# First-tile row staging buffer in the input projection and the early load of the second activation tile

A Trainium2 kernel in raw Bass, reviewed for correctness before it was run.

## The reference

~~~python
import jax, jax.numpy as jnp
from jax import lax
import numpy as np
D_MODEL = 1024
BATCH = 1
SEQ = 2048
DEPTH = 1
DEC_BATCH = 1
DEC_SEQ = 1024
PAST_LEN = 128
MIX_WIDTH = D_MODEL
A_HEADS = 4
A_HEAD_DIM = MIX_WIDTH // 8
A_WIDTH = A_HEADS * A_HEAD_DIM
B_GROUPS = 4
B_GROUP_DIM = MIX_WIDTH // 8
B_WIDTH = B_GROUPS * B_GROUP_DIM
POOL_WINDOWS = (2, 4, 8, 16)
D_FF = ((8 * D_MODEL // 3 + 255) // 256) * 256
EPS = 1e-6
kernel_name = 'hybrid_fourier_pool_encoder'
def rmsnorm(x, g):
    xf = x.astype(jnp.float32)
    r = lax.rsqrt(jnp.mean(xf * xf, axis=-1, keepdims=True) + EPS)
    return (xf * r * g.astype(jnp.float32)).astype(x.dtype)
def fourier_mix(za, w_a):
    f = jnp.fft.fftn(za.astype(jnp.float32), axes=(1, 3), norm='ortho').real
    f = f.astype(za.dtype)
    return jnp.einsum('bshc,hcd->bshd', f, w_a)
def centred_mean(u, k):
    s = u.shape[1]
    cs = jnp.concatenate([jnp.zeros_like(u[:, :1]), jnp.cumsum(u, axis=1)], axis=1)
    t = jnp.arange(s)
    lo = jnp.clip(t - k // 2, 0, s)
    hi = jnp.clip(t + k // 2, 0, s)
    sums = jnp.take(cs, hi, axis=1) - jnp.take(cs, lo, axis=1)
    cnt = (hi - lo).astype(jnp.float32)
    return sums / cnt[None, :, None]
def pool_mix(zb, w_b, scale_b):
    zf = zb.astype(jnp.float32)
    pooled = jnp.stack([centred_mean(zf[:, :, g], POOL_WINDOWS[g]) for g in range(B_GROUPS)], axis=2)
    d = (pooled - zf).astype(zb.dtype)
    y = jnp.einsum('bsgc,gcd->bsgd', d, w_b)
    return y * scale_b.reshape(B_GROUPS, B_GROUP_DIM)
def encoder_layer(x, norm1_g, w_in, w_fourier, w_pool, pool_scale, w_out, norm2_g, w_gate, w_up, w_down):
    b, s, _ = x.shape
    h = rmsnorm(x, norm1_g)
    z = h @ w_in
    za = z[..., :A_WIDTH].reshape(b, s, A_HEADS, A_HEAD_DIM)
    zb = z[..., A_WIDTH:].reshape(b, s, B_GROUPS, B_GROUP_DIM)
    ya = fourier_mix(za, w_fourier).reshape(b, s, A_WIDTH)
    yb = pool_mix(zb, w_pool, pool_scale).reshape(b, s, B_WIDTH)
    x = x + jnp.concatenate([ya, yb], axis=-1) @ w_out
    h = rmsnorm(x, norm2_g)
    x = x + (jax.nn.silu(h @ w_gate) * (h @ w_up)) @ w_down
    return x
def trunk(x, norm1_g, w_in, w_fourier, w_pool, pool_scale, w_out, norm2_g, w_gate, w_up, w_down, normf_g):
    for l in range(DEPTH):
        x = encoder_layer(x, norm1_g[l], w_in[l], w_fourier[l], w_pool[l], pool_scale[l], w_out[l],
                          norm2_g[l], w_gate[l], w_up[l], w_down[l])
    return rmsnorm(x, normf_g)
def setup_inputs(seed: int = 0) -> dict:
    key = jax.random.key(seed)
    ks = jax.random.split(key, 16)
    f32 = jnp.float32
    def nrm(k, shape, fan_in):
        return jax.random.normal(k, shape, f32) * (fan_in ** -0.5)
    return {
        'x_prompt': jax.random.normal(ks[0], (BATCH, SEQ, D_MODEL), f32),
        'x_sample': jax.random.normal(ks[1], (DEC_BATCH, DEC_SEQ, D_MODEL), f32),
        'norm1_g': 1.0 + 0.02 * jax.random.normal(ks[2], (DEPTH, D_MODEL), f32),
        'w_in': nrm(ks[3], (DEPTH, D_MODEL, MIX_WIDTH), D_MODEL),
        'w_fourier': nrm(ks[4], (DEPTH, A_HEADS, A_HEAD_DIM, A_HEAD_DIM), A_HEAD_DIM),
        'w_pool': nrm(ks[5], (DEPTH, B_GROUPS, B_GROUP_DIM, B_GROUP_DIM), B_GROUP_DIM),
        'pool_scale': 1.0 + 0.02 * jax.random.normal(ks[6], (DEPTH, B_WIDTH), f32),
        'w_out': nrm(ks[7], (DEPTH, MIX_WIDTH, D_MODEL), MIX_WIDTH),
        'norm2_g': 1.0 + 0.02 * jax.random.normal(ks[8], (DEPTH, D_MODEL), f32),
        'w_gate': nrm(ks[9], (DEPTH, D_MODEL, D_FF), D_MODEL),
        'w_up': nrm(ks[10], (DEPTH, D_MODEL, D_FF), D_MODEL),
        'w_down': nrm(ks[11], (DEPTH, D_FF, D_MODEL), D_FF),
        'normf_g': 1.0 + 0.02 * jax.random.normal(ks[12], (D_MODEL,), f32),
    }
def reference(x_prompt, x_sample, norm1_g, w_in, w_fourier, w_pool, pool_scale, w_out, norm2_g, w_gate, w_up, w_down, normf_g):
    y_prompt = trunk(x_prompt, norm1_g, w_in, w_fourier, w_pool, pool_scale, w_out, norm2_g, w_gate, w_up, w_down, normf_g)
    y_sample = trunk(x_sample, norm1_g, w_in, w_fourier, w_pool, pool_scale, w_out, norm2_g, w_gate, w_up, w_down, normf_g)
    return (y_prompt, y_sample)
_drawn_inputs = setup_inputs
def setup_inputs(seed=0):
    import zlib
    import numpy as np
    out = dict(_drawn_inputs(seed))
    spreads = {}
    factors = {'norm1_g': 4.09, 'pool_scale': 5.19, 'norm2_g': 13.121, 'normf_g': 8.335}
    for name, (base, spread) in spreads.items():
        noise = np.random.default_rng([zlib.crc32(name.encode()), seed]).standard_normal(out[name].shape)
        drawn = base * np.exp(spread * noise) if base else spread * noise
        out[name] = __import__('jax').numpy.asarray(drawn.astype(out[name].dtype))
    for name, factor in factors.items():
        out[name] = (out[name] * factor).astype(out[name].dtype)
    return out
~~~

## The kernel before

This version passed the check below.

Parts that the change does not touch are left out, as marked.

~~~python
import math
from collections import namedtuple
from contextlib import ExitStack
import numpy as np
import concourse.bass as bass
from concourse import mybir
F32 = mybir.dt.float32
F32R = mybir.dt.float32r
ALU = mybir.AluOpType
ACT = mybir.ActivationFunctionType
P = 128
D = 1024
KT = D // P
SEQS = (2048, 1024)
TOKENS = sum(SEQS)
HALF = 512
EPS = 1e-6
HEADS = 4
WINDOWS = (2, 4, 8, 16)
PAD = max(WINDOWS) // 2
BASE = 256
D_FF = 2816
FT = D_FF // P
SCRATCH = (SEQS[0] // 2 + SEQS[0] // 4) + (SEQS[0] // 2 + 1)
DMA = 16
ROW = 4 * P
BLOCK = 2 * HALF
NB = TOKENS // BLOCK
A_ORDER = (0, 3, 4, 1, 5, 6, 2)
Programs = namedtuple("Programs", "sync gpsimd scalar vector tensor")
ActFeed = namedtuple("ActFeed", "round_a round_w copy_first silu_first second_tile rest")
DveFeed = namedtuple("DveFeed", "make_t rest_of_a rest_of_w u_sums up_of_odd second_tile rest")
SpFeed = namedtuple("SpFeed", "first_weights second_weights rest")
PeFeed = namedtuple("PeFeed", "first_tile rest")
SQUARE = 32
ROWS = P // SQUARE
def levels(S):
    out = []
    while S > BASE:
        out.append(S)
        S //= 2
    return out
def table_places():
    at, places = 0, {}
    for M in levels(max(SEQS)):
        for part in ("cos", "sin"):
            places[M, part] = at
            at += (M // 4 // P) * (M // 4)
    for part in ("cos", "sin"):
        places[BASE, part] = at
        at += (BASE // P) * BASE
    return places, at
def fourier_tables():
    places, width = table_places()
    table = np.zeros((P, width))
    def put(key, rows_by_cols):
        rows, cols = rows_by_cols.shape
        for t in range(rows // P):
            table[:, places[key] + t * cols:places[key] + (t + 1) * cols] = rows_by_cols[t * P:(t + 1) * P]
    for M in levels(max(SEQS)):
        odd = 2 * np.arange(M // 4) + 1
        put((M, "cos"), np.cos(2 * np.pi / M * (np.outer(np.arange(M // 4), odd) % M)))
        sin = np.sin(2 * np.pi / M * (np.outer(np.arange(M // 4) + 1, odd) % M))
        sin[-1] *= 0.5
        put((M, "sin"), sin)
    angle = 2 * np.pi / BASE * (np.outer(np.arange(BASE), np.arange(BASE)) % BASE)
    put((BASE, "cos"), np.cos(angle))
    put((BASE, "sin"), -np.sin(angle))
    angle = 2 * np.pi / P * (np.outer(np.arange(P), np.arange(P)) % P)
    channel = np.concatenate([np.cos(angle), np.sin(angle)], axis=1) / np.sqrt(P)
    return table.astype(np.float32), channel.astype(np.float32)
def edge_counts():
    out = []
    for k in WINDOWS:
        out += [k / (t + k // 2) for t in range(k // 2)]
        out += [k / (k - t) for t in range(k // 2)]
    return np.tile(np.array(out, np.float32), (P, 1))
class Ahead:
    def __init__(self, nc, ctx):
        self.nc = nc
        self.bottom = -(-nc.sbuf_base // ROW) * ROW
        TW = table_places()[1]
        tables = self.bottom + 4 * (2 + HEADS) * P
        above = tables + 4 * TW
        self.tables_bytes = above - self.bottom
        def sb(name, shape, dt, offset):
            return nc.alloc_sbuf_tensor_at(name, shape, dt, offset=offset)
        def sem(name):
            return ctx.enter_context(nc.semaphore(name))
        K = 1024
        self.chan_loaded = sem("chan_loaded")
        self.tab_lo = sb("tab_lo", [P, TW], F32R, tables)
        self.tab_raw = sb("tab_raw", [P, TW], F32, tables)
        self.y_raw = [sb(f"y_raw{i}", [P, KT, 2 * P], F32, tables + 8 * K * i) for i in range(2)]
        self.zy = sb("zy", [P, HEADS * SEQS[0]], F32, above)
        self.xin = [sb("xin0", [P, 4, D], F32, above), sb("xin1", [P, 4, D], F32, tables)]
        self.chan = sb("chan", [P, 2, P], F32, above + 8 * K)
        self.wf = sb("wf", [P, HEADS, P], F32, above + 9 * K)
        at = above + 16 * K
        self.h_hi = [sb("h_hi0", [P, KT, HALF], F32R, at + 32 * K), sb("h_hi1", [P, KT, HALF], F32R, at)]
        self.h_lo = [sb("h_lo0", [P, KT, HALF], F32R, at + 48 * K), sb("h_lo1", [P, KT, HALF], F32R, at + 16 * K)]
        at += 32 * K
        self.tab_hi = sb("tab_hi", [P, TW], F32R, at)
        self.scratch_at = at + 4 * TW
        self.junk = sb("junk1", [P, D], mybir.dt.bfloat16, at + 32 * K)
        at = self.scratch_at + 4 * SCRATCH
        at = -(-at // ROW) * ROW
        self.w_place = at
        self.chan_w_at = (self.bottom + K, at + 18 * K + 2 * K + 768)
        at += 64 * K
        self.z_out = sb("z_out", [P, 2, HALF], F32, at)
        self.still = sb("still", [P, HALF], F32R, at)
        at += 4 * K
        self.folds_at = at
        at += 8 * K
        WIDE = HALF + PAD
        self.zb = sb("zb", [P, 4, PAD + WIDE + PAD], F32, at)
        at += 16 * (PAD + WIDE + PAD)
        self.zk = sb("zk", [P, 3, WIDE], F32, at)
        at += 12 * WIDE
        self.win = [sb(f"win{i}", [P, PAD + WIDE + PAD], F32, at + i * 4 * (PAD + WIDE + PAD)) for i in range(2)]
        at += 8 * (PAD + WIDE + PAD)
        self.edges = sb("edges", [P, sum(WINDOWS)], F32, at)
        at += 4 * sum(WINDOWS)
        assert at <= nc.sbuf_usable_end // ROW * ROW
        small = self.bottom
        self.eye1 = sb("eye1", [P, P], F32, small)
        self.gain1 = sb("gain1", [P, KT], F32, small + 512)
        self.warm = sb("warm", [P, 2], F32, small + 544)
        self.norm1 = [sb(f"{name}1", [P, 2, 4], F32, small + 576 + 32 * i)
                      for i, name in enumerate(("sumsq", "var", "std", "tmp", "rstd"))]
        self.gain2 = sb("gain2", [P, KT], F32, small + 768)
        self.gain_rows = sb("gain_rows", [P, KT], F32, small + 800)
        self.same_row = sb("same_row", [P, P], F32, small + K)
        self.norm_blocks = [sb(f"{name}_blocks", [P, HALF // SQUARE], F32, small + K + 512 + 64 * i)
                            for i, name in enumerate(("sumsq", "var", "std", "tmp", "rstd"))]
        self.x_turned = sb("x_turned", [P, 4, HALF], F32, self.folds_at)
        self.gain2_loaded = sem("gain2_loaded")
        self.w_out_raw = [sb(f"wout_raw{i}", [P, 2, 4, HALF], F32, above + 16 * K * i) for i in range(2)]
        self.pool_chain = sem("pool_chain")
        self.group_done = sem("group_done")
        self.tab_loaded = sem("tab_loaded")
        self.z_loaded = sem("zh_loaded0")
        self.row_loaded = [sem(f"row_loaded{i}") for i in range(KT)]
        self.y_loaded = sem("y_loaded")
        self.end = nc.sbuf_usable_end // ROW * ROW
        def kb(n):
            return self.bottom + n * K
        self.kb = kb
        self.below = lambda n: self.end - n * K
        self.zy1 = sb("zy1", [P, HEADS * SEQS[1]], F32, self.end - 16 * K)
        self.x1 = sb("x1", [P, 4, D], F32, self.end - 16 * K)
        self.h_out = sb("h_out", [P, 2, KT, P], F32, self.end - 24 * K)
        self.raw = sb("w_raw", [P, 2, 2 * D], F32, self.end - 48 * K)
        self.a_place = (kb(3), kb(151), kb(132), kb(28), kb(60), kb(52), kb(76))
        self.a_raw = [sb(f"a_raw{i}", [P, 4, HALF], F32, at) for i, at in enumerate(self.a_place)]
        self.bank = [ctx.enter_context(nc.psum_tensor(f"bank{i}", [P, HALF], F32)) for i in range(8)]
        self.z_ready = sem("z_ready")
        self.z_staged = sem("z_staged")
        self.chan_w_made = sem("chan_w_made")
        self.tab_ready = sem("tab_ready")
        self.pool_weights_made = sem("wb_made")
        self.pool_weights_staged = sem("wb_staged")
        self.cos_sin_ready = sem("cos_sin_ready")
        self.stage_done = sem("stage_done")
        self.z_stored = [sem(f"z_stored{i}") for i in range(4)]
        self.y_stored = [sem(f"y_stored{i}") for i in range(2)]
        self.d_stored = [sem(f"d_stored{i}") for i in range(2)]
        self.x1_stored = [sem(f"x1_stored{i}") for i in range(4)]
        self.h_stored = [sem(f"h_stored{i}") for i in range(2)]
        self.raw_loaded = [sem(f"raw_loaded{i}") for i in range(2)]
        self.a_loaded = [sem(f"a_loaded{i}") for i in range(7)]
        self.w_out_hi = sb("wout_hi", [P, 2, KT, HALF], F32R, kb(60))
        self.w_out_lo = [sb(f"wout_lo{i}", [P, 2, 4, HALF], F32R, kb(at)) for i, at in enumerate((167, 132))]
        self.y_hi = [sb(f"y_hi{t}", [P, KT, P], F32R, kb(at)) for t, at in enumerate((159, 100, 92, 104))]
        self.y_lo = [sb(f"y_lo{t}", [P, KT, P], F32R, kb(at)) for t, at in enumerate((163, 108, 96, 112))]
        self.w_hi_done = sem("wout_hi_done")
        self.w_ready = sem("wout_ready")
        self.y_hi_done = sem("y_hi_done")
        self.y_ready = sem("y_ready")
        assert self.end - 56 * K >= kb(150)
        self.pair_ready = sem("pair_ready")
        self.xn_ready = sem("xn_ready3")
        self.x1_ready = sem("x1_ready")
        self.transposed = sem("transposed3")
        self.h_staged = sem("h_staged3")
class Pooled:
    def __init__(self, ahead, y_scr):
        self.ahead, self.y_scr = ahead, y_scr
        self.chained = 0
        self.stores = [0, 0]
    def chain(self, pool, ins):
        self.chained += 1
        ins.then_inc(self.ahead.pool_chain, 1)
        pool.wait_ge(self.ahead.pool_chain, self.chained)
    def begin(self, pool):
        zb, zk = self.ahead.zb, self.ahead.zk
        for g in range(4):
            pool.memset(zb[:, g, 0:2 * PAD], 0.0)
            pool.memset(zb[:, g, HALF + 2 * PAD:], 0.0)
        for g in range(2):
            pool.memset(zk[:, g, 0:PAD], 0.0)
        self.chain(pool, pool.memset(zk[:, 2, 0:PAD], 0.0))
    def group(self, pool, j, g, own=None):
        ahead = self.ahead
        zk, win, edges = ahead.zk, own or ahead.win, ahead.edges
        WIDE = HALF + PAD
        k = WINDOWS[g]
        edge_at = sum(WINDOWS[:g])
        z = ahead.zb[:, g, :]
        begins, ends = j * HALF in (0, SEQS[0]), (j + 1) * HALF in (SEQS[0], TOKENS)
        for i in range(0 if own else 2):
            if self.stores[i]:
                pool.wait_ge(ahead.d_stored[i], self.stores[i] * DMA)
        lo, hi = PAD, PAD + WIDE
        if k == 2:
            a = 0
            self.chain(pool, pool.tensor_tensor(win[a][:, lo:hi], z[:, lo - 1:hi - 1], z[:, lo:hi], ALU.subtract))
            if begins:
                self.chain(pool, pool.memset(win[a][:, 2 * PAD:2 * PAD + 1], 0.0))
        else:
            lo, hi = lo - k // 2 + 1, hi + k // 2 - 1
            b, a = 0, 1
            self.chain(pool, pool.tensor_tensor(win[a][:, lo:hi], z[:, lo - 1:hi - 1], z[:, lo:hi], ALU.add))
            n = 2
            while n < k:
                lo, hi = lo + n // 2, hi - n // 2
                a, b = b, a
                self.chain(pool, pool.tensor_tensor(win[a][:, lo:hi], win[b][:, lo - n // 2:hi - n // 2],
                                                    win[b][:, lo + n // 2:hi + n // 2], ALU.add))
                n *= 2
            if begins:
                w = win[a][:, 2 * PAD:2 * PAD + k // 2]
                self.chain(pool, pool.tensor_tensor(w, w, edges[:, edge_at:edge_at + k // 2], ALU.mult))
            if ends:
                w = win[a][:, PAD + WIDE - k // 2:PAD + WIDE]
                self.chain(pool, pool.tensor_tensor(w, w, edges[:, edge_at + k // 2:edge_at + k], ALU.mult))
            b, a = a, b
            self.chain(pool, pool.tensor_tensor(win[a][:, PAD:PAD + WIDE], win[b][:, PAD:PAD + WIDE], zk[:, g - 1, :],
                                                ALU.subtract))
        first, last = (2 * PAD if begins else PAD), (PAD + WIDE if ends else WIDE)
        token = j * HALF + first - 2 * PAD
        pool.dma_start(self.y_scr[HEADS + g, :, token:token + last - first], win[a][:, first:last]).then_inc(ahead.d_stored[a], DMA)
        self.stores[a] += 1
        if ends:
            if g:
                pool.memset(zk[:, g - 1, 0:PAD], 0.0)
            pool.memset(z[:, 0:2 * PAD], 0.0).then_inc(ahead.group_done, 1)
        else:
            if g:
                pool.tensor_copy(zk[:, g - 1, 0:PAD], zk[:, g - 1, HALF:WIDE])
            pool.tensor_copy(z[:, 0:2 * PAD], z[:, HALF:HALF + 2 * PAD]).then_inc(ahead.group_done, 1)
        pool.wait_ge(ahead.group_done, j * 4 + g + 1)
def three_products(pe, out, w_hi, w_lo, m_hi, m_lo, first, last, **checks):
    pe.matmul(out, w_hi, m_hi, start=first, stop=False, **checks)
    pe.matmul(out, w_hi, m_lo, start=False, stop=False, **checks)
    return pe.matmul(out, w_lo, m_hi, start=False, stop=last, **checks)
def refined_rstd(dve, chain, done, std, var, tmp, rstd):
    dve.reciprocal(tmp, std).then_inc(chain, 1)
    dve.wait_ge(chain, done + 1)
    dve.scalar_tensor_tensor(out=rstd, in0=tmp, scalar=-0.5, in1=tmp, op0=ALU.mult, op1=ALU.mult).then_inc(chain, 1)
    dve.wait_ge(chain, done + 2)
    dve.tensor_tensor(rstd, rstd, var, ALU.mult).then_inc(chain, 1)
    dve.wait_ge(chain, done + 3)
    dve.scalar_tensor_tensor(out=rstd, in0=rstd, scalar=1.5, in1=tmp, op0=ALU.add, op1=ALU.mult).then_inc(chain, 1)
    dve.wait_ge(chain, done + 4)
def by_square(ap):
    return ap.rearrange("p (c a i) -> p a c i", a=ROWS, i=SQUARE)
def project_in(nc, ctx, ahead, mixer, pooled, x, w_in, g1, ident, z_scr, table, channel, w_fourier, edge):
    NJ = TOKENS // HALF
    def sem(name):
        return ctx.enter_context(nc.semaphore(name))
    w_hi = nc.alloc_sbuf_tensor_at("win_hi", [P, KT, D], F32R, offset=ahead.w_place)
    w_lo = nc.alloc_sbuf_tensor_at("win_lo", [P, KT, D], F32R, offset=ahead.w_place + 4 * KT * D)
    w_raw = nc.alloc_sbuf_tensor_at("win_raw", [P, KT, D], F32, offset=ahead.w_place + 4 * KT * D)
    xin, h_hi, h_lo, z_out = ahead.xin, ahead.h_hi, ahead.h_lo, ahead.z_out
    zb, zk, edges = ahead.zb, ahead.zk, ahead.edges
    WIDE = HALF + PAD
    junk, eye, gain, warm = ahead.junk, ahead.eye1, ahead.gain1, ahead.warm
    sumsq, var, std, tmp, rstd = ahead.norm1
    sumsq_blocks, var_blocks, std_blocks, tmp_blocks, rstd_blocks = ahead.norm_blocks
    gain_rows, same_row, x_turned = ahead.gain_rows, ahead.same_row, ahead.x_turned
    x_rows = xin[1]
    NBLK = HALF // SQUARE
    RUN = D // ROWS
    norm_bank = ahead.bank[7]
    tab_hi, tab_lo, tab_raw, parts = ahead.tab_hi, ahead.tab_lo, ahead.tab_raw, mixer.parts
    z_ps, t_ps = ahead.bank[:4], ahead.bank[4:]
    const_loaded = sem("const_loaded1")
    constants_made = sem("constants_made1")
    GAIN_MADE = DMA + ROWS * ROWS
    sums_made = sem("sums_made1")
    x_loaded = [sem(f"x_loaded{i}") for i in range(2)]
    x_first = [sem(f"x_first{i}") for i in range(2)] + x_loaded
    edge_loaded = sem("edge_loaded")
    tab_hi_done = sem("tab_hi_done")
    w_hi_done = sem("win_hi_done")
    w_ready = sem("win_ready")
    warm_ready = sem("warm_ready")
    left_scaled = sem("left_scaled")
    squares_done = sem("squares_done1")
    var_ready = sem("var_ready1")
    std_ready = sem("std_ready1")
    rstd_chain = sem("rstd_chain1")
    xn_ready = sem("xn_ready1")
    transposed = sem("transposed1")
    h_hi_done = sem("h_hi_done1")
    h_ready = sem("h_ready1")
    z_ready, z_staged = ahead.z_ready, ahead.z_staged
    z_stored = ahead.z_stored
    def row_part(t, side):
        return xin[0][:, t, :].rearrange("p (a s c i) -> p s a c i", a=ROWS, s=2, i=SQUARE)[:, side.start // HALF]
    def sync(sp):
        def load_x(j, slot):
            rows = x[bass.ds(j * HALF, HALF), :].rearrange("(b k) (a e) -> a k b e", k=SQUARE, a=ROWS)
            for a in range(ROWS):
                sp.dma_start(xin[slot][a * SQUARE:(a + 1) * SQUARE, :, :].rearrange("p q (b e) -> p (q b) e", e=RUN),
                             rows[a]).then_inc(x_loaded[slot], DMA)
        def store_z(j, c):
            sp.wait_ge(z_staged, j * KT + c + 1)
            sp.dma_start(z_scr[c, :, bass.ds(j * HALF, HALF)], z_out[:, c % 2, :]).then_inc(z_stored[c], DMA)
        for t in range(4):
            sp.dma_start(xin[0][:, t, :], x[t * P:(t + 1) * P, :]).then_inc(x_first[t], DMA)
        sp.dma_start(eye[:, :], ident).then_inc(const_loaded, DMA)
        for d in range(KT):
            for a in range(ROWS):
                first = a * RUN + d * SQUARE
                sp.dma_start(w_raw[a * SQUARE:(a + 1) * SQUARE, d, :], w_in[first:first + SQUARE, :]).then_inc(ahead.row_loaded[d], DMA)
        sp.wait_ge(transposed, KT)
        load_x(1, 1)
        sp.dma_start(edges[:, :], edge).then_inc(edge_loaded, DMA)
        with sp.Fori(0, NJ // 2 - 1) as it:
            for slot in range(2):
                sp.wait_ge(transposed, (it * 2 + slot + 1) * KT)
                load_x(it * 2 + slot + 2, slot)
                for c in range(HEADS):
                    store_z(it * 2 + slot, c)
        sp.wait_ge(transposed, (NJ - 1) * KT)
        sp.wait_ge(z_stored[0], SEQS[0] // HALF * DMA)
        sp.dma_start(ahead.zy[:, 0:SEQS[0]], z_scr[0, :, 0:SEQS[0]]).then_inc(ahead.z_loaded, DMA)
        sp.dma_start(ahead.chan[:, :, :], channel.rearrange("p (a c) -> p a c", a=2)).then_inc(ahead.chan_loaded, DMA)
        sp.dma_start(ahead.wf[:, :, :], w_fourier.rearrange("h c d -> c h d")).then_inc(ahead.chan_loaded, DMA)
        for c in range(HEADS):
            store_z(NJ - 2, c)
        sp.wait_ge(transposed, NJ * KT)
        sp.dma_start(tab_raw[:, :], table).then_inc(ahead.tab_loaded, DMA)
        for c in range(HEADS):
            store_z(NJ - 1, c)
    def gpsimd(pool):
        for a in range(ROWS):
            for m in range(ROWS):
                pool.wait_ge(constants_made, DMA + a * ROWS + m)
                pool.tensor_copy(gain[a * SQUARE:(a + 1) * SQUARE, :].rearrange("p (t m) -> p m t", m=ROWS)[:, m, :],
                                 gain_rows[m * SQUARE:(m + 1) * SQUARE, 2 * a:2 * a + 2]).then_inc(constants_made, 1)
        pool.wait_ge(constants_made, GAIN_MADE)
        pooled.begin(pool)
        pool.wait_ge(const_loaded, DMA)
        blocks = [slice(a * SQUARE, (a + 1) * SQUARE) for a in range(ROWS)]
        pool.tensor_tensor(same_row[:, blocks[0]], eye[:, blocks[0]], eye[:, blocks[1]], ALU.add).then_inc(constants_made, 1)
        for a in range(2, ROWS):
            pool.wait_ge(constants_made, GAIN_MADE + a - 1)
            pool.tensor_tensor(same_row[:, blocks[0]], same_row[:, blocks[0]], eye[:, blocks[a]], ALU.add).then_inc(constants_made, 1)
        pool.wait_ge(constants_made, GAIN_MADE + ROWS - 1)
        for a in range(1, ROWS):
            pool.tensor_copy(same_row[:, blocks[a]], same_row[:, blocks[0]]).then_inc(constants_made, 1)
        pool.wait_ge(edge_loaded, DMA)
        for j in range(NJ):
            for g in range(4 if j < NJ - 1 else 3):
                pool.wait_ge(z_staged, j * KT + HEADS + g + 1)
                pooled.group(pool, j, g)
    def scalar(act):
        def first_squares():
            for t in range(4):
                act.wait_ge(x_first[t], DMA)
                if t:
                    act.wait_ge(squares_done, t)
                act.activation(junk[:, :], xin[0][:, t, :], ACT.Square,
                               accum_out=sumsq[:, 0, t:t + 1]).then_inc(squares_done, 1)
                if t % 2:
                    act.wait_ge(var_ready, t // 2 + 1)
                    act.activation(std[:, 0, t - 1:t + 1], var[:, 0, t - 1:t + 1], ACT.Sqrt).then_inc(std_ready, 1)
        def squares(j, n, slot):
            act.wait_ge(x_loaded[slot], n * ROWS * DMA + DMA)
            for b in range(NBLK):
                q, run = b // 4, slice(b % 4 * RUN, (b % 4 + 1) * RUN)
                act.wait_ge(squares_done, 4 + (j - 1) * NBLK + max(b - 3, 0))
                act.activation(junk[:, run], xin[slot][:, q, run], ACT.Square,
                               accum_out=sumsq_blocks[:, b:b + 1]).then_inc(squares_done, 1)
        def root(j):
            act.wait_ge(var_ready, j + 2)
            act.activation(std_blocks[:, :], var_blocks[:, :], ACT.Sqrt).then_inc(std_ready, 1)
        def round_h(j, slot, d, first=False):
            act.wait_ge(transposed, j * KT + d + 1)
            act.activation(h_hi[slot][:, d, :], (t_ps[d % 4] if first else x_turned[:, d % 4, :])[:, :], ACT.Identity,
                           scale=gain[:, d:d + 1]).then_inc(h_hi_done, 1)
        def stage_z(j, c, first=False):
            act.wait_ge(z_ready, j * KT + c + 1)
            if c < HEADS:
                if c >= 2:
                    act.wait_ge(z_stored[c - 2], (j + 1) * DMA)
                elif not first:
                    act.wait_ge(z_stored[c + 2], j * DMA)
                act.activation(z_out[:, c % 2, :], z_ps[c % 4][:, :], ACT.Copy).then_inc(z_staged, 1)
                return
            g = c - HEADS
            if not first:
                act.wait_ge(ahead.group_done, j * 4 + (g - 3))
            staged = act.activation(zb[:, g, 2 * PAD:2 * PAD + HALF], z_ps[c % 4][:, :], ACT.Copy)
            if g:
                staged = act.activation(zk[:, g - 1, PAD:WIDE], z_ps[c % 4][:, :], ACT.Copy, scale=float(WINDOWS[g]))
            staged.then_inc(z_staged, 1)
        def step(j, n_next, slot, first=False):
            squares(j + 1, n_next, 1 - slot)
            before = 5 if first else 3
            for c in range(before):
                stage_z(j, c, first)
                if c == before - 1:
                    root(j + 1)
            for k in range(max(KT - before, 4)):
                for d in range(2 * k, min(2 * k + 2, KT)):
                    round_h(j + 1, 1 - slot, d)
                if before + k < KT:
                    stage_z(j, before + k, first)
        act.dma_start(gain_rows[:, :], g1).then_inc(constants_made, DMA)
        act.wait_ge(warm_ready, 1)
        act.activation(warm[:, 1:2], warm[:, 0:1], ACT.Sqrt)
        first_squares()
        for d in range(KT):
            act.wait_ge(ahead.row_loaded[d], ROWS * DMA)
            act.activation(w_hi[:, d, :], w_raw[:, d, :], ACT.Copy).then_inc(w_hi_done, 1)
            if d == 0:
                act.wait_ge(rstd_chain, 2 * 4)
                for side, done in ((slice(0, HALF), left_scaled), (slice(HALF, D), xn_ready)):
                    act.activation(by_square(x_rows[:, 2, side]), row_part(2, side), ACT.Copy, scale=rstd[:, 0, 2:3]).then_inc(done, 1)
                act.wait_ge(constants_made, GAIN_MADE)
            round_h(0, 0, d, first=True)
        step(0, 1, 0, first=True)
        with act.Fori(0, (NJ - 2) // 2) as it:
            step(it * 2 + 1, it + 1, 1)
            step(it * 2 + 2, it + 2, 0)
        act.wait_ge(ahead.tab_loaded, DMA)
        for c in range(KT - 1):
            stage_z(NJ - 1, c)
            if c < 4:
                act.activation(tab_hi[:, parts[c]], tab_raw[:, parts[c]], ACT.Copy).then_inc(tab_hi_done, 1)
        mixer.copy_channel_weights(act, 0)
        act.wait_ge(z_ready, NJ * KT)
        mixer.copy_channel_weights(act, 1)
        stage_z(NJ - 1, KT - 1)
    def vector(dve):
        def rows_norm(tiles, count, squares):
            dve.wait_ge(squares_done, squares)
            dve.tensor_scalar(var[:, 0, tiles], sumsq[:, 0, tiles], 1.0 / D, EPS, ALU.mult, ALU.add).then_inc(var_ready, 1)
            dve.wait_ge(std_ready, count + 1)
            refined_rstd(dve, rstd_chain, count * 4, std[:, 0, tiles], var[:, 0, tiles], tmp[:, 0, tiles], rstd[:, 0, tiles])
        def norm(j, slot):
            dve.wait_ge(sums_made, j)
            dve.tensor_scalar(var_blocks[:, :], norm_bank[:, 0:NBLK], 1.0 / D, EPS, ALU.mult, ALU.add).then_inc(var_ready, 1)
            dve.wait_ge(std_ready, j + 2)
            refined_rstd(dve, rstd_chain, (j + 1) * 4, std_blocks[:, :], var_blocks[:, :], tmp_blocks[:, :], rstd_blocks[:, :])
            for q in range(4):
                part = xin[slot][:, q, :].rearrange("p (b e) -> p b e", e=RUN)
                dve.tensor_tensor(part, part, rstd_blocks[:, 4 * q:4 * q + 4].unsqueeze(2).broadcast_to([P, 4, RUN]),
                                  ALU.mult).then_inc(xn_ready, 1)
        def turn(j, slot, d):
            if d == 0:
                dve.wait_ge(xn_ready, j * 4 + 4)
            dve.wait_ge(h_ready, j * KT + max(d - 3, 0))
            runs = xin[slot][:, :, :].rearrange("p q (b e) -> p (q b) e", e=RUN)
            dve.transpose(x_turned[:, d % 4, :].rearrange("p (b k) -> p b k", k=SQUARE),
                          runs[:, :, d * SQUARE:(d + 1) * SQUARE]).then_inc(transposed, 1)
        def rest_of_h(j, slot, d, first=False):
            dve.wait_ge(h_hi_done, j * KT + d + 1)
            dve.scalar_tensor_tensor(out=h_lo[slot][:, d, :], in0=(t_ps[d % 4] if first else x_turned[:, d % 4, :])[:, :],
                                     scalar=gain[:, d:d + 1], in1=h_hi[slot][:, d, :].bitcast(F32), op0=ALU.mult,
                                     op1=ALU.subtract).then_inc(h_ready, 1)
        def step(j, slot):
            norm(j + 1, 1 - slot)
            for d in range(3):
                turn(j + 1, 1 - slot, d)
            for d in range(KT):
# ... lines 482 to 487 left out
        for t in range(2):
            dve.tensor_scalar(by_square(x_rows[:, t, :]), xin[0][:, t, :].rearrange("p (a c i) -> p a c i", a=ROWS, i=SQUARE),
                              rstd[:, 0, t:t + 1], None, ALU.mult).then_inc(xn_ready, 1)
        rows_norm(slice(2, 4), 1, 4)
        for side, done in ((slice(0, HALF), left_scaled), (slice(HALF, D), xn_ready)):
            dve.tensor_scalar(by_square(x_rows[:, 3, side]), row_part(3, side), rstd[:, 0, 3:4], None, ALU.mult).then_inc(done, 1)
        dve.wait_ge(constants_made, GAIN_MADE)
        for d in range(KT):
# ... lines 496 to 511 left out
    def tensor(pe):
        def transposes(d):
# ... lines 514 to 517 left out
            for t in range(4):
                mm = pe.transpose(t_ps[d % 4][:, t * P:(t + 1) * P], x_rows[:, t, d * P:(d + 1) * P], eye[:, :])
            mm.then_inc(transposed, 1)
        def row_sums(j):
# ... lines 522 to 547 left out
        for t in range(2):
            pe.wait_ge(xn_ready, t + 1)
            for d in range(4):
                pe.transpose(t_ps[d][:, t * P:(t + 1) * P], x_rows[:, t, d * P:(d + 1) * P], eye[:, :])
        warm_up(2)
        pe.wait_ge(left_scaled, 2)
        for d in range(4):
            for t in range(2, 4):
                mm = pe.transpose(t_ps[d][:, t * P:(t + 1) * P], x_rows[:, t, d * P:(d + 1) * P], eye[:, :])
            mm.then_inc(transposed, 1)
        warm_up(2)
# ... lines 559 to 594 left out
class Mixer:
    def __init__(self, nc, ahead, ctx):
        places, TW = table_places()
        top = levels(max(SEQS))
        SMAX = max(SEQS)
        NCOL = 4
        def plan(S):
# ... lines 602 to 620 left out
            for i, (f, part) in enumerate(tiles):
                M = next((M for M in lv if fold_at[M, part] <= f < fold_at[M, part] + M // 4 // P), BASE)
# ... lines 623 to 633 left out
        UV = max(len(p["tiles"]) for p in plans)
        NF = max(p["n_fold"] for p in plans)
        CREDIT = 4
# ... lines 637 to 650 left out
        self.fold_chain = ctx.enter_context(nc.semaphore("fold_chain"))
        self.fold_done = ctx.enter_context(nc.semaphore("fold_done"))
        self.ch_ready = ctx.enter_context(nc.semaphore("ch_ready"))
# ... lines 654 to 660 left out
        self.chan_w_ready = ctx.enter_context(nc.semaphore("chan_w_ready"))
# ... lines 662 to 668 left out
    def level_differences(self, dve, q, h, level):
        (places, TW, top, SMAX, NCOL, plans, UV, NF, CREDIT, ch0, fold0, chain0, stage0, tok0, parts) = self.plan_values
        p = plans[q]
        S, L, M = SEQS[q], len(p["levels"]), p["levels"][level]
# ... lines 673 to 680 left out
    def level_source(self, q, h, level):
        S = SEQS[q]
# ... lines 683 to 730 left out
def mix(nc, ctx, ahead, mixer, pooled, w_out, z_scr, y_scr, w_pool, pool_gain, g2):
    (places, TW, top, SMAX, NCOL, plans, UV, NF, CREDIT, ch0, fold0, chain0, stage0, tok0, parts) = mixer.plan_values
    K = 1024
    W_OUT_TILES = (0, 1, 2)
    def sb(name, shape, dt, at):
        return nc.alloc_sbuf_tensor_at(name, shape, dt, offset=ahead.w_place + at)
    def sem(name):
        return ctx.enter_context(nc.semaphore(name))
# ... lines 739 to 749 left out
    WIN = PAD + HALF + PAD + PAD
# ... lines 751 to 759 left out
    BASE_PLACE = 2
# ... lines 761 to 777 left out
    def sync(sp):
        def load_head(q, h):
            S = SEQS[q]
# ... lines 781 to 816 left out
    def scalar(act):
# ... lines 818 to 823 left out
        for q, S in enumerate(SEQS):
            p = plans[q]
            G, L = len(p["groups"]), len(p["levels"])
# ... lines 827 to 878 left out
    def vector(dve):
# ... lines 880 to 894 left out
        def outputs(q, h, level):
            S, L, M = SEQS[q], len(plans[q]["levels"]), plans[q]["levels"][level]
# ... lines 897 to 951 left out
    def tensor(pe):
# ... lines 953 to 956 left out
        def channel_products(q, h, g, first=False):
            p = plans[q]
            G = len(p["groups"])
# ... lines 960 to 978 left out
        def level_products(q, h, level):
            p = plans[q]
            M = p["levels"][level]
# ... lines 982 to 992 left out
        def body(q, h, following):
            p = plans[q]
            G = len(p["groups"])
# ... lines 996 to 1037 left out
def project_out(nc, ctx, ahead, y_scr, x, x1_scr, ha_scr):
    NT = TOKENS // P
    PAIR = 2 * P
    LAST = NT // 2 - 1
# ... lines 1042 to 1044 left out
    def sem(name):
        return ctx.enter_context(nc.semaphore(name))
# ... lines 1047 to 1057 left out
    T_PARTS = ((0, 0), (1, 1), (0, 1), (1, 0))
# ... lines 1059 to 1066 left out
    U = sb("u_sum", [P, HALF], F32, kb(1))
# ... lines 1068 to 1086 left out
    READY_AT = {A11: 1, S1: 2, A12: 3, S2: 4, A22: 5, S3: 6, S4: 7}
# ... lines 1088 to 1320 left out
    def vector(dve, feed):
# ... lines 1322 to 1482 left out
        STORED = NT // 4 * DMA
# ... lines 1484 to 1529 left out
    def tensor(pe, feed):
# ... lines 1531 to 1563 left out
        W = ((w_hi[:, 0, 0:4, :], w_lo[0][:, 0, :, :]), (t_hi[T1], t_lo[T1]), (t_hi[T2], t_lo[T2]),
             (w_hi[:, 0, 4:8, :], w_lo[1][:, 0, :, :]), (t_hi[T3], t_lo[T3]), (w_hi[:, 1, 4:8, :], w_lo[1][:, 1, :, :]),
             (t_hi[T4], t_lo[T4]))
        BANK = (0, 2, 1, 0, 3, 2, 3)
        MORE = (False, False, False, True, False, True, True)
# ... lines 1569 to 1617 left out
def ffn(nc, ctx, ahead, x1_scr, ha_scr, s_scr, w_gate, w_up, w_down, gf, out):
    NK = FT // 2
    TILES = NB * FT
    PASSES = (
# ... lines 1622 to 1630 left out
    SUM_AT = (1, 2, 3, 4, 0, 5, 6)
    NPASS = len(PASSES)
    PRODUCTS = NPASS * NB
    STEPS = PRODUCTS * NK
    CHUNKS = (slice(0, 4), slice(4, 8), slice(8, NK))
    STAGES = 3
    LEAD = 5
    HEAD_DONE, ALL_DONE = 4, 6
    def sb(name, shape, dt, offset):
        return nc.alloc_sbuf_tensor_at(name, shape, dt, offset=offset)
    def sem(name):
        return ctx.enter_context(nc.semaphore(name))
# ... lines 1643 to 1739 left out
    LAST = PRODUCTS - 1
    NT = TOKENS // P
    STORED, H_STORED = NT // 4 * DMA, NT // 4 * (3 * DMA)
# ... lines 1743 to 2412 left out
def encoder(nc, x, w_in, w_fourier, w_pool, w_out, w_gate, w_up, w_down, g1, g2, gf, pool_gain,
            table, channel, edge, ident, out):
    def scratch(name, shape):
        return nc.dram_tensor(name, shape, F32, kind="Internal").ap()
# ... lines 2417 to 2463 left out
def kernel(x_prompt, x_sample, norm1_g, w_in, w_fourier, w_pool, pool_scale, w_out, norm2_g, w_gate, w_up, w_down, normf_g):
# ... lines 2465 to 2493 left out
    args = [nc.dram_tensor(k, v.shape, mybir.dt.from_np(v.dtype), kind="ExternalInput").ap() for k, v in arrays.items()]
    out = nc.dram_tensor("out", (TOKENS, D), F32, kind="ExternalOutput").ap()
# ... lines 2496 to 2500 left out
~~~

## The change

The first token tile is scaled into a row buffer before TensorE transposes it, and that buffer used to be `xin[1]`. The change gives it an SBUF place of its own, `x_rows`, over memory that is idle during the first tile. With `xin[1]` free from the start, SP can queue the load of tile 1 right behind the weights. SP no longer has to wait for the first tile's eight increments of `transposed`, so the load overlaps the first tile's work.

~~~diff
--- before.py
+++ after.py
@@ -133,8 +133,9 @@
         self.gain_rows = sb("gain_rows", [P, KT], F32, small + 800)
         self.same_row = sb("same_row", [P, P], F32, small + K)
         self.norm_blocks = [sb(f"{name}_blocks", [P, HALF // SQUARE], F32, small + K + 512 + 64 * i)
                             for i, name in enumerate(("sumsq", "var", "std", "tmp", "rstd"))]
+        self.x_rows = sb("x_rows", [P, 4, D], F32, above + 16 * K)
         self.x_turned = sb("x_turned", [P, 4, HALF], F32, self.folds_at)
         self.gain2_loaded = sem("gain2_loaded")
         self.w_out_raw = [sb(f"wout_raw{i}", [P, 2, 4, HALF], F32, above + 16 * K * i) for i in range(2)]
         self.pool_chain = sem("pool_chain")
@@ -279,9 +280,9 @@
     junk, eye, gain, warm = ahead.junk, ahead.eye1, ahead.gain1, ahead.warm
     sumsq, var, std, tmp, rstd = ahead.norm1
     sumsq_blocks, var_blocks, std_blocks, tmp_blocks, rstd_blocks = ahead.norm_blocks
     gain_rows, same_row, x_turned = ahead.gain_rows, ahead.same_row, ahead.x_turned
-    x_rows = xin[1]
+    x_rows = ahead.x_rows
     NBLK = HALF // SQUARE
     RUN = D // ROWS
     norm_bank = ahead.bank[7]
     tab_hi, tab_lo, tab_raw, parts = ahead.tab_hi, ahead.tab_lo, ahead.tab_raw, mixer.parts
@@ -325,9 +326,8 @@
         for d in range(KT):
             for a in range(ROWS):
                 first = a * RUN + d * SQUARE
                 sp.dma_start(w_raw[a * SQUARE:(a + 1) * SQUARE, d, :], w_in[first:first + SQUARE, :]).then_inc(ahead.row_loaded[d], DMA)
-        sp.wait_ge(transposed, KT)
         load_x(1, 1)
         sp.dma_start(edges[:, :], edge).then_inc(edge_loaded, DMA)
         with sp.Fori(0, NJ // 2 - 1) as it:
             for slot in range(2):
~~~

## The check

The check is the build for the chip, then a run in the instruction-level simulator with its race detector on. The run must end, and the outputs must be finite and agree with the reference within bounds. The ways it can end:

A. it passes
B. a data race: two accesses to the same memory (SBUF, PSUM or DRAM) that nothing orders, a PSUM bank conflict among them
C. a semaphore race: a wait that different increments can meet, or an increment or clear that is not ordered with a wait and can change what the wait sees
D. deadlock or hang: instructions wait on each other for ever, whether the build finds the cycle, the simulator stops, or the run times out
E. NaN or inf turns up in an output or on the way
F. wrong values: finite, but they differ from the reference by more than the check allows
G. a read of memory that was never written or still holds another tile's data, or an access out of bounds
H. the build refuses the kernel: no space, an operand or instruction that the hardware rules do not allow, or a check of the builder such as low-precision accumulation
I. the chip stops the program with an error

## The review, before the run

**Placement of `x_rows`.** It is 16 KiB at `above + 16K`. `h_hi1` has exactly that range, because `at = above + 16 * K`. `zy` and `w_out_raw[1]` also cover it. `xin0` ends at `above + 16K`, and `h_hi0` and `h_lo0` start at 48K and 64K, so neither touches it.

**`x_rows` against `h_hi[1]`.** ACT first writes `h_hi[1]` in `round_h(1, 1, d)`, behind `transposed >= KT + d + 1`. The first eight increments come from PE and cover every transpose that reads `x_rows`. The ninth comes from DVE's `turn(1, ...)`, behind `h_ready >= 8`. That needs `h_hi_done` 8, which needs `transposed` 8. This is safe.

**`x_rows` against `zy`.** The `zy` load waits for `transposed >= (NJ - 1) * KT` and for `z_stored[0]`. It is late enough for this alias.

**`xin[1]` without the wait.** It covers `bottom + 3K` to `bottom + 19K`. `tab_raw`, `tab_lo`, `y_raw` and `a_raw0` share that range but are used much later. `same_row` and the norm blocks end below `bottom + 2K`. Nothing shown touches `xin[1]` during the first tile now, so the bytes themselves are free.

**`edges`.** Its load also moves earlier. It lies past `win`, and Pool waits for `edge_loaded`. This is safe.

**Later loads.** `load_x(2, 0)` still waits for `transposed >= 8`, and `load_x(3, 1)` for 16. These are unchanged.

**Semaphores of the loads: the least trusted place.** The list is `x_first = [sem(f"x_first{i}") for i in range(2)] + x_loaded`. So `x_first[2]` is `x_loaded[0]` and `x_first[3]` is `x_loaded[1]`. Row tile 3 of the first block therefore adds 16 to `x_loaded[1]`. `load_x(1, 1)` adds `ROWS * DMA` = 64 to the same semaphore, in four DMAs.

ACT's `first_squares` does `act.wait_ge(x_first[t], DMA)`, which for t = 3 means `x_loaded[1] >= 16`. It then reads `xin[0][:, 3, :]`. Before the change this was sound. `transposed >= KT` needs the scaled rows, which need `rstd`, which needs the four squares, which need this wait to have passed. The deleted line was thus also what kept the 64 increments behind the wait for 16.

After the change, SP issues four x loads, `eye`, 32 weight loads and `load_x(1, 1)` with no wait in between. Up to 80 increments can be outstanding while ACT waits for 16. A mixture of partial increments, some of them from the four new DMAs, can meet that wait before row tile 3 has landed.

Queue order does not repair this. The Trainium skill's DMA page says that completion is not FIFO per issuing engine and that two DMAs in flight sharing one semaphore can satisfy a wait early. The long run of weight loads makes the bad order unlikely in time, but a race detector judges by ordering.

The later wait in `squares(1, 1, 1)` is for 1·64 + 16 = 80, the full total, so it is sound. `x_loaded[0]` is also sound, because `load_x(2, 0)` still follows `transposed >= 8`.

**Deadlock.** Only a wait was removed and the totals are unchanged.

**Shapes and dtypes.** `x_rows` has the shape and dtype of `xin[1]`. Every byte that the transposes read is written by ACT or DVE first.

**Numerics.** The arithmetic is the same.

The missing order could also be reported as a data race on `xin[0][:, 3, :]`, but the shared semaphore is the direct cause. A separate semaphore for row tile 3, or keeping `load_x(1, 1)` behind `squares_done >= 4`, would close it.

A 9%, B 7%, C 79%, D 1%, E 0.5%, F 1%, G 1%, H 1%, I 0.5%

Forecast: C

## The result

The version failed with a semaphore race.

~~~text
SemaphoreRace: SP (I-303) increments semaphore 163:x_loaded1 from 16 to 32 and is not ordered after Activation (I-1757)'s wait for it >= 16, which can be met by SP (I-269) (incremented it to 16) and also by this update: on hardware the wait may pass after either.
~~~

## The repair

A later version passed the same check. Against the failing version:

~~~diff
--- before.py
+++ after.py
@@ -286,19 +286,19 @@
     RUN = D // ROWS
     norm_bank = ahead.bank[7]
     tab_hi, tab_lo, tab_raw, parts = ahead.tab_hi, ahead.tab_lo, ahead.tab_raw, mixer.parts
     z_ps, t_ps = ahead.bank[:4], ahead.bank[4:]
     const_loaded = sem("const_loaded1")
     constants_made = sem("constants_made1")
     GAIN_MADE = DMA + ROWS * ROWS
     sums_made = sem("sums_made1")
     x_loaded = [sem(f"x_loaded{i}") for i in range(2)]
-    x_first = [sem(f"x_first{i}") for i in range(2)] + x_loaded
+    x_first = [sem(f"x_first{i}") for i in range(2)] + [x_loaded[0], ahead.tab_loaded]
     edge_loaded = sem("edge_loaded")
     tab_hi_done = sem("tab_hi_done")
     w_hi_done = sem("win_hi_done")
     w_ready = sem("win_ready")
     warm_ready = sem("warm_ready")
     left_scaled = sem("left_scaled")
     squares_done = sem("squares_done1")
     var_ready = sem("var_ready1")
     std_ready = sem("std_ready1")
@@ -373,20 +373,20 @@
             for t in range(4):
                 act.wait_ge(x_first[t], DMA)
                 if t:
                     act.wait_ge(squares_done, t)
                 act.activation(junk[:, :], xin[0][:, t, :], ACT.Square,
                                accum_out=sumsq[:, 0, t:t + 1]).then_inc(squares_done, 1)
                 if t % 2:
                     act.wait_ge(var_ready, t // 2 + 1)
                     act.activation(std[:, 0, t - 1:t + 1], var[:, 0, t - 1:t + 1], ACT.Sqrt).then_inc(std_ready, 1)
-        def squares(j, n, slot):
-            act.wait_ge(x_loaded[slot], n * ROWS * DMA + DMA)
+        def squares(j, loads, slot):
+            act.wait_ge(x_loaded[slot], loads)
             for b in range(NBLK):
                 q, run = b // 4, slice(b % 4 * RUN, (b % 4 + 1) * RUN)
                 act.wait_ge(squares_done, 4 + (j - 1) * NBLK + max(b - 3, 0))
                 act.activation(junk[:, run], xin[slot][:, q, run], ACT.Square,
                                accum_out=sumsq_blocks[:, b:b + 1]).then_inc(squares_done, 1)
         def root(j):
             act.wait_ge(var_ready, j + 2)
             act.activation(std_blocks[:, :], var_blocks[:, :], ACT.Sqrt).then_inc(std_ready, 1)
         def round_h(j, slot, d, first=False):
@@ -404,19 +404,19 @@
                 return
             g = c - HEADS
             if not first:
                 act.wait_ge(ahead.group_done, j * 4 + (g - 3))
             staged = act.activation(zb[:, g, 2 * PAD:2 * PAD + HALF], z_ps[c % 4][:, :], ACT.Copy)
             if g:
                 staged = act.activation(zk[:, g - 1, PAD:WIDE], z_ps[c % 4][:, :], ACT.Copy, scale=float(WINDOWS[g]))
             staged.then_inc(z_staged, 1)
         def step(j, n_next, slot, first=False):
-            squares(j + 1, n_next, 1 - slot)
+            squares(j + 1, n_next * ROWS * DMA + slot * DMA, 1 - slot)
             before = 5 if first else 3
             for c in range(before):
                 stage_z(j, c, first)
                 if c == before - 1:
                     root(j + 1)
             for k in range(max(KT - before, 4)):
                 for d in range(2 * k, min(2 * k + 2, KT)):
                     round_h(j + 1, 1 - slot, d)
                 if before + k < KT:
@@ -432,19 +432,19 @@
                 act.wait_ge(rstd_chain, 2 * 4)
                 for side, done in ((slice(0, HALF), left_scaled), (slice(HALF, D), xn_ready)):
                     act.activation(by_square(x_rows[:, 2, side]), row_part(2, side), ACT.Copy, scale=rstd[:, 0, 2:3]).then_inc(done, 1)
                 act.wait_ge(constants_made, GAIN_MADE)
             round_h(0, 0, d, first=True)
         step(0, 1, 0, first=True)
         with act.Fori(0, (NJ - 2) // 2) as it:
             step(it * 2 + 1, it + 1, 1)
             step(it * 2 + 2, it + 2, 0)
-        act.wait_ge(ahead.tab_loaded, DMA)
+        act.wait_ge(ahead.tab_loaded, 2 * DMA)
         for c in range(KT - 1):
             stage_z(NJ - 1, c)
             if c < 4:
                 act.activation(tab_hi[:, parts[c]], tab_raw[:, parts[c]], ACT.Copy).then_inc(tab_hi_done, 1)
         mixer.copy_channel_weights(act, 0)
         act.wait_ge(z_ready, NJ * KT)
         mixer.copy_channel_weights(act, 1)
         stage_z(NJ - 1, KT - 1)
     def vector(dve):
~~~

## Which parts matter

Each of these was run through the same check:

- only the part of the repair at lines 295 to 295 (from `x_first = [sem(f"x_first{i}") for i in range(2)] + x_loaded`) of the failing version: deadlocked ("DeadlockException: Deadlock detected! / simulate(): machine quiescent with 51 timeline(s) still parked — deadlock: /   core 0 I-1342: parked on SemWait { wait: SyncWait { sync_type: semaphore, id: 116, ant_name: Some("z_staged"), wait_mode: sem_ge_imm, wait_value: Some(5), wait_reg: None }, receive_overhead_ns: 35 }")
- the repair without its part at lines 382 to 383 (from `def squares(j, n, slot):`) of the failing version: deadlocked ("DeadlockException: Deadlock detected! / simulate(): machine quiescent with 51 timeline(s) still parked — deadlock: /   core 0 I-1342: parked on SemWait { wait: SyncWait { sync_type: semaphore, id: 116, ant_name: Some("z_staged"), wait_mode: sem_ge_imm, wait_value: Some(5), wait_reg: None }, receive_overhead_ns: 35 }")
- the repair without its part at lines 413 to 413 (from `squares(j + 1, n_next, 1 - slot)`) of the failing version: failed with a semaphore race ("SemaphoreRace: Activation (I-1798) waits for semaphore $163 x_loaded1 >= 1, which can be met by SP (I-303) (incremented it to 16) and also by SP (I-306) (incremented it to 64): on hardware the wait may pass after either.")
- the repair without its part at lines 441 to 441 (from `act.wait_ge(ahead.tab_loaded, DMA)`) of the failing version: failed with a data race ("RaceCondition: Single-core race (core 0) / READ(tab_raw_50) without proper synchronization with prior op WRITE(tab_raw_50) that updates tab_loaded to 32, but this READ only waited on tab_loaded >= 16. The prior op is SDMA packets on HWDGE queue of SP (qSPDynamicHW) engines 0,1,2,3,4,5,6,7,8,9,10,11,12,13,14,15 (#81 on engine 0). / Prior Instruction I-453 :  SP DMACopy wait:S[transposed1]>=48 out=[dt.float32@tab_raw_50_set:[[6400, 128], [1, 6400]]] in=[dt.float32@in_table_set:[[6400, 128], [1, 6400]]] queue=qSPDynamicHW mode=Copy oob_is_err=True cce_op=Al")
- only the part of the repair at lines 382 to 383 (from `def squares(j, n, slot):`) of the failing version: failed with a semaphore race, as before
- only the part of the repair at lines 413 to 413 (from `squares(j + 1, n_next, 1 - slot)`) of the failing version: failed with a semaphore race, as before

## Why

**The shared semaphore.** The line `x_first = [sem(f"x_first{i}") for i in range(2)] + x_loaded` makes `x_first[3]` the same semaphore as `x_loaded[1]`. Row tile 3 of the first block adds 16 to it, and ACT waits for that with `act.wait_ge(x_first[t], DMA)`. `load_x(1, 1)` adds 16 four times to the same semaphore.

**What the change removed.** Until the change, `sp.wait_ge(transposed, KT)` stood before `load_x(1, 1)`. Eight increments of `transposed` need the scaled rows. Those need `rows_norm(slice(2, 4), 1, 4)`, which waits for four squares. The fourth square comes after ACT's wait for tile 3. The deleted line therefore ordered every later increment of `x_loaded1` behind that wait, besides protecting the buffer. Giving the rows their own place, `x_rows`, replaced only the buffer protection.

**The message.** SP's code issues the four row tiles, then `eye`, then 8 × 4 = 32 weight loads, then `load_x(1, 1)`. If I-269 is row tile 3, then `eye` is I-270, the weights are I-271 to I-302, and I-303 is the first of the four new loads. That is the update the tool reports "from 16 to 32". The only ACT wait on this semaphore for 16 is the one in `first_squares`. It can be met by tile 3 or, on hardware, by the new load.

**The repair.** The cure is line 295, which moves tile 3's increment to `ahead.tab_loaded`. The next increment there is the table load, which waits for `transposed` of `NJ * KT` = 48. That is far behind ACT's first wait, so the order is real and the check is not merely silenced.

The other parts correct counts that line 295 changes:

- `x_loaded[1]` now totals 64 after `load_x(1, 1)`, while `squares` still asked for 64 + 16 = 80. With line 295 alone, ACT stops at that wait, which stands in `step` before `stage_z(j, c, first)`. Pool waits for `z_staged` of 5, which only those later ACT instructions supply. SP's next load into slot 1 needs `transposed` of 16, which also depends on ACT. The run deadlocked, and the parked wait it prints is for `z_staged` 5.
- Lines 382–383 and 413 belong together. The wait becomes `n_next * ROWS * DMA + slot * DMA`: multiples of 64 for `x_loaded[1]`, and 16 more for `x_loaded[0]`, which still carries row tile 2. Without 382–383 the old formula gives 64 · 64 + 16 = 4112, and the run deadlocked. Without 413 the wait is for 1, and the run reported a semaphore race, because I-303 and also I-306 can meet that wait.
- Line 441 raises the table wait to `2 * DMA`. Without it, tile 3's 16 meets the wait, and the run reported a data race on `tab_raw`.

Lines 382–383 alone, and line 413 alone, left the original race.

**Not settled.** Restoring the deleted wait while keeping `x_rows` was not run. Neither was a dedicated semaphore for tile 3 with the `squares` counts corrected.

## On a chip

Harm is possible: ACT could square `xin[0][:, 3, :]` before all of it had landed, giving a wrong sum of squares and wrong scaling for those rows, with no error raised. This rests on the DMA page of the Trainium skill, which says that completion is not FIFO per issuing engine and that two DMAs sharing one semaphore have let a wait pass early on trn2. Here 33 loads stand between the two, so some DMA engines would have to run far ahead of others; nothing shown measures how often that happens.

## The review in hindsight

The forecast and the cause were right. The deciding step was expanding the list: "`x_first[2]` is `x_loaded[0]` and `x_first[3]` is `x_loaded[1]`". The review then asked what else the deleted wait had ordered, beyond the reuse of `xin[1]`. It also judged by ordering, although the weight loads make the bad order unlikely in time.

One real flaw is in the remedy. The review says "A separate semaphore for row tile 3, or keeping `load_x(1, 1)` behind `squares_done >= 4`, would close it." A separate semaphore by itself takes 16 out of `x_loaded[1]`, which then reaches 64. The review had just noted that `squares(1, 1, 1)` waits for "1·64 + 16 = 80, the full total", and it did not carry that number over. The run of line 295 alone, which moves the increment in the same way, deadlocked. The other remedy named there was not run.

Its finding that the places of `x_rows` and `xin[1]` are free agrees with the later version, which keeps both and passed.

## What to carry to other kernels

When a wait is deleted because a buffer no longer needs it, list every semaphore that the released instructions increment, and check that none of these increments can now meet an earlier wait on those semaphores in place of one that it counts. Expand aliases such as lists of semaphores joined together, because two names can count on one semaphore. When an increment is moved to another semaphore, recompute every later threshold on both: the runs here gave deadlocks where a threshold was too high, and a semaphore race or a data race where one was too low.
